# State-space layer, then sigmoid stick-breaking attention over prompt and paged samples

A Trainium2 kernel in Tile, and a series of changes to it. Each change is traced through the code, then its result is given.

The kernel runs a state-space layer over 2048 prompt columns and 8 sample columns, then an attention layer whose last phase is `phase_b2`. That phase walks 320 units from `plan_b2`: tensor forms scores in PSUM, scalar applies the sigmoid, vector runs a reversed product scan, vector and gpsimd multiply, and tensor transposes the weights, which scalar copies to `wT`. `vals` accumulates a group's one or two m in one `psO` bank, gates the result into a one-slot `y`, and leaves the second half of `y` and its store to `yT` to a deferred `gated` call in `rest`. `sample_vals` streams cached pages alongside, and `out_tiles` reads `yT` back for the output projection. Data dependencies and tile slots order the engines, and `OrderedCore` also keeps tensor and scalar in program order during this phase.

## The inputs

The reference program's inputs, by name, type and shape:

~~~text
x_prompt: float32 [1, 2048, 1024]
x_sample: float32 [8, 1, 1024]
c_prompt: float32 [1, 1024]
c_sample: float32 [8, 1024]
state_ssm_re: float32 [1, 8, 64, 64]
state_ssm_im: float32 [1, 8, 64, 64]
cache_k: float32 [160, 128, 16, 64]
cache_v: float32 [160, 128, 16, 64]
page_table: int32 [8, 16]
g_pre_a: float32 [1, 1024]
g_post_a: float32 [1, 1024]
w_mod_a: float32 [1, 1024, 3072]
b_mod_a: float32 [1, 3072]
w_in_a: float32 [1, 1024, 2048]
lam_re: float32 [1, 64, 64]
lam_im: float32 [1, 64, 64]
log_dt: float32 [1, 64]
bmat_re: float32 [1, 64, 64, 16]
bmat_im: float32 [1, 64, 64, 16]
cmat_re: float32 [1, 64, 16, 64]
cmat_im: float32 [1, 64, 16, 64]
d_skip: float32 [1, 1024]
w_glu: float32 [1, 1024, 1024]
b_glu: float32 [1, 1024]
w_out_a: float32 [1, 1024, 1024]
g_kv: float32 [1024]
w_mod_kv: float32 [1024, 2048]
b_mod_kv: float32 [2048]
w_kv: float32 [1024, 2048]
g_pre_b: float32 [1, 1024]
g_post_b: float32 [1, 1024]
w_mod_b: float32 [1, 1024, 3072]
b_mod_b: float32 [1, 3072]
w_in_b: float32 [1, 1024, 2048]
sb_bias: float32 [1, 16]
w_out_b: float32 [1, 1024, 1024]
~~~

## The kernel

This version passes the check below. Parts that the changes do not touch are left out, as marked.

~~~python
from contextlib import ExitStack
import numpy as np
import concourse.bass as bass
import concourse.tile as tile
from concourse import mybir
FT = mybir.dt.float32
FR = mybir.dt.float32r
BF = mybir.dt.bfloat16
I32 = mybir.dt.int32
AF = mybir.ActivationFunctionType
OP = mybir.AluOpType
PSUM = bass.MemoryType.PSUM
DRAM = bass.MemoryType.DRAM
D = 1024
SEQ = 2048
NS = 8
NG = 64
GC = 16
PS = 64
NH = 16
HD = 64
NPG = 16
KT = 8
NGP = NG // 2
CH = 256
NC1 = SEQ + NS
EPS = 1e-6
PW = 196
HS = 4
LAG = 3
GROUPS = ((3, 2), (7, 6), (5, 4), (1,), (0,))
OUT_STEPS = 15
def dram(ap, offset, dims):
    return bass.AP(tensor=ap.tensor, offset=ap.offset + offset, ap=[list(d) for d in dims])
class Ordered:
    def __init__(self, tc, engine):
        self.tc, self.engine = tc, engine
    def __getattr__(self, name):
        f = getattr(self.engine, name)
        def call(*a, **k):
            return self.tc.keep_in_program_order(f(*a, **k))
        return call
class OrderedCore:
    def __init__(self, tc, nc):
        self.nc = nc
        for n in ("tensor","scalar"):
            setattr(self, n, Ordered(tc, getattr(nc, n)))
    def __getattr__(self, name):
        return getattr(self.nc, name)
class Kern:
    def __init__(self, tc, ins, outs, scr):
        self.tc, self.nc, self.I, self.O, self.scr = tc, tc.nc, ins, outs, scr
    def mm(self, out, lhsT, rhs, start, stop):
        self.nc.tensor.matmul(out, lhsT, rhs, start=start, stop=stop, skip_group_check=True)
    def tr(self, out, in_):
        n = in_.shape[0]
        b = in_.start_partition()
        self.nc.tensor.transpose(out, in_, self.idf[b:b + n, b:b + n])
    def rsqrt(self, pool, ss, n, m, tag):
        nc = self.nc
        v = pool.tile([128, m], FT, tag=tag + "v", name="rsv")[:n]
        y = pool.tile([128, m], FT, tag=tag + "y", name="rsy")[:n]
        t = pool.tile([128, m], FT, tag=tag + "t", name="rst")[:n]
        nc.vector.tensor_scalar(v, ss, 1.0 / D, EPS, OP.mult, OP.add)
        nc.vector.tensor_scalar(y.bitcast(I32), v.bitcast(I32), -0.5, 1597463007.0, OP.mult, OP.add)
        for _ in range(3):
            nc.vector.scalar_tensor_tensor(t, y, -0.5, y, OP.mult, OP.mult)
            nc.vector.tensor_tensor(t, t, v, OP.mult)
            nc.vector.scalar_tensor_tensor(y, t, 1.5, y, OP.add, OP.mult)
        return y
    def pool(self, ctx, name, bufs=1, side="left"):
        return ctx.enter_context(self.tc.tile_pool(name=name, bufs=bufs, side=side, reuse_waits="tile"))
    def run(self):
        with ExitStack() as ctx:
            tc = self.tc
            self.turns, self.X, self.V, self.Q = {}, {}, {}, {}
            self.cp = ctx.enter_context(tc.tile_pool(name="cp", bufs=1))
            with ExitStack() as c:
                with tc.tile_pool(name="ps", bufs=2, space=PSUM) as self.ps:
                    self.nC = 2
                    self.consts()
                    self.rp = ctx.enter_context(tc.tile_pool(name="rp", bufs=3))
# ... lines 83 to 86 left out
                with tc.tile_pool(name="ps1", bufs=5, space=PSUM, reuse_waits="tile") as self.ps:
# ... lines 88 to 90 left out
            self.ps = ctx.enter_context(tc.tile_pool(name="ps2", bufs=2, space=PSUM, reuse_waits="tile"))
            self.phase_b2()
    def consts(self):
        nc, cp = self.nc, self.cp
        self.idf = cp.tile([128, 128], FT, name="idf")
# ... lines 96 to 98 left out
        sel = cp.tile([128, 32], FT, name="sel")
        sel2 = cp.tile([128, 32], FT, name="sel2")
# ... lines 101 to 104 left out
        self.sel4 = cp.tile([128, 4], FT, name="sel4")
        nc.vector.tensor_reduce(self.sel4, self.idf.rearrange("p (a b) -> p a b", a=4), axis=mybir.AxisListType.X, op=OP.add)
        self.idb = cp.tile([128, 128], BF, name="idb")
        nc.vector.tensor_copy(self.idb, self.idf)
        self.msk = cp.tile([128, 256], BF, name="msk")
# ... lines 110 to 112 left out
        self.zero = cp.tile([128, 1], FT, name="zero")
        nc.vector.memset(self.zero, 0.0)
        self.one = cp.tile([128, 1], FT, name="one")
        nc.vector.memset(self.one, 1.0)
    def psA(self):
        return self.ps.tile([128, 512], FT, tag="A", name="psA")
    def psB(self):
        return self.ps.tile([128, 2, 512], FT, tag="B", name="psB")
    def psC(self):
        return self.ps.tile([128, 512], FT, tag="C", name="psC", bufs=self.nC)
    def psZ(self):
        return self.ps.tile([128, 512], FT, tag="Z", name="psZ", bufs=2)
    def vectors(self, pool):
        nc, I = self.nc, self.I
        rows = pool.tile([112, 128], FT, name="vrows")
# ... lines 128 to 136 left out
        self.vT = self.cp.tile([128, 112], FT, name="vT")
        nc.vector.tensor_copy(self.vT, p[:, :112])
    def silu_c(self, pool):
        nc, I = self.nc, self.I
        c = pool.tile([72, 128], FT, name="crow")
        nc.sync.dma_start(c[0:8], dram(I["c_prompt"], 0, [[128, 8], [1, 128]]))
        nc.sync.dma_start(c[8:72], dram(I["c_sample"], 0, [[128, 64], [1, 128]]))
        sg = pool.tile([72, 128], FT, name="csig")
# ... lines 145 to 149 left out
        self.cT = self.cp.tile([128, KT, 32], FT, name="cT")
        nc.vector.memset(self.cT, 0.0)
        nc.vector.tensor_copy(self.cT[:, :, 0:9], p[:, :72].rearrange("p (n k) -> p k n", k=KT))
    def mod_wide(self, pool, w, c0, width, kparts):
# ... lines 154 to 157 left out
        for q in range(kparts):
            wt = pool.tile([128, step, width], FT, tag="mw", name="mw", bufs=4)
# ... lines 160 to 164 left out
        m = pool.tile([128, width], FT, tag="msb", name="msb")
# ... lines 166 to 171 left out
    def mod_finish(self, p, dst, f0, nf, b_mod, g, one):
        nc = self.nc
        d = dst[:, f0:f0 + nf, :]
        sh = [128, nf, 9]
        nc.vector.tensor_add(d, p, self.vT[:, b_mod + f0:b_mod + f0 + nf, None].to_broadcast(sh))
        if g is not None:
            gg = self.vT[:, g + f0:g + f0 + nf, None].to_broadcast(sh)
            nc.vector.scalar_tensor_tensor(d, d, one, gg, OP.add, OP.mult)
    def mod_tiles(self, kind, n):
        return [self.cp.tile([128, KT, 9], FT, name=f"mod_{kind}{i}") for i in range(n)]
    def mods_later(self, pool, todo):
        nc = self.nc
        jobs = [(j, f) for j in todo for f in range(KT)]
        def load(j, f):
# ... lines 186 to 188 left out
            for q in range(2):
                t = pool.tile([128, 4, 128], FT, tag="mw", name="mw", bufs=3)
# ... lines 191 to 193 left out
        def finish(m, j, f):
# ... lines 195 to 198 left out
            if gd is not None and f % 4 == 3:
# ... lines 200 to 202 left out
                r = self.rp.tile([128, 512], FT, tag="wraw", name="mrow")[:9]
# ... lines 204 to 207 left out
        for i, (j, f) in enumerate(jobs):
# ... lines 209 to 215 left out
            m = pool.tile([128, 128], FT, tag="msb", name="msb", bufs=2)
# ... lines 217 to 223 left out
    def s5_params(self, pool, pool2):
        nc, I, cp = self.nc, self.I, self.cp
        V = nc.vector
        n = [0]
        def t(shape=(128, NGP), dt=FT):
            n[0] += 1
            return pool.tile(list(shape), dt, name=f"s5t{n[0]}", tag=f"s5t{n[0]}")
# ... lines 231 to 235 left out
        raw = [pool.tile([32, 2048], FT, tag="s5raw", name="s5raw", bufs=4) for _ in range(4)]
# ... lines 237 to 243 left out
        for a in range(4):
            st = pool.tile([128, 128], FT, tag="s5h", name="s5h", bufs=4)
# ... lines 246 to 248 left out
        self.dcol = self.s5c.tile([64, NGP], FT, name="dcol")
# ... lines 250 to 258 left out
        MAGIC = 12582912.0
        def rnd(x, scale):
            k = t()
            V.tensor_scalar(k, x, scale, MAGIC, OP.mult, OP.add)
            V.tensor_scalar(k, k, MAGIC, None, OP.subtract)
            return k
# ... lines 265 to 310 left out
        W = t((128, 2, NGP))
        V.tensor_mul(W[:, 1], d1, sg)
        V.tensor_mul(W[:, 0], d2, sg)
        self.aP1 = self.s5c.tile([128, 2, NGP], FT, name="aP1")
# ... lines 315 to 332 left out
        PP = pool2.tile([128, NGP, PW], FT, name="PP")
# ... lines 334 to 410 left out
        self.h0S = self.s5c.tile([128, NS, NG], FT, name="h0S")
# ... lines 412 to 415 left out
        self.esamp = self.s5c.tile([128, 2, NGP, NS], FT, name="esamp")
        self.fin = self.s5c.tile([128, 2, NGP], FT, name="fin")
    def kpad_zero(self, pool):
        nc = self.nc
        zz = pool.tile([128, 112], FT, name="zz")
        nc.gpsimd.memset(zz, 0.0)
        self.kpad = self.scr("kpad", [NG, GC, 15, GC])
        nc.sync.dma_start(dram(self.kpad, 0, [[8 * 240, 128], [240, 8], [1, 112]]), zz[:, None, :].to_broadcast([128, 8, 112]))
    def s5_prep(self, gp):
        nc, sp = self.nc, self.sp
        V, G = nc.vector, nc.gpsimd
        tile_ = lambda shape, tag, bufs=1, dt=FT: sp.tile(shape, dt, tag=tag, name=tag, bufs=bufs)
        P = tile_([128, PW], "P", 3)
        nc.sync.dma_start(P, self.pd[:, gp])
        apr, api = P[:, 0:9], P[:, 9:18]
        C = P[:, 50:82].rearrange("p (r o) -> p r o", r=2)
        B = P[:, 18:50].rearrange("p (r c) -> p r c", r=2)
        w = P[:, 82:114].rearrange("p (r n) -> p r n", r=2)
        vr, vi = P[:, 114:130], P[:, 130:146]
        EP = tile_([128, 2, 8, 16], "EP")
# ... lines 436 to 458 left out
    def s5_mats(self, gp, P, EP, tab, F9):
        nc, sp = self.nc, self.sp
        V, G = nc.vector, nc.gpsimd
        tile_ = lambda shape, tag, bufs=1, dt=FT: sp.tile(shape, dt, tag=tag, name=tag, bufs=bufs)
# ... lines 463 to 473 left out
        T = tile_([128, 2, 128], "T", 2)
# ... lines 475 to 481 left out
    def s5_first(self, gp, P, wE, T, tab, F9):
        nc, sp = self.nc, self.sp
        V, G = nc.vector, nc.gpsimd
        tile_ = lambda shape, tag, bufs=1, dt=FT: sp.tile(shape, dt, tag=tag, name=tag, bufs=bufs)
        U = tile_([128, 2, 272], "U", 3)
# ... lines 487 to 511 left out
        S = tile_([128, 2, 272], "S", 2)
# ... lines 513 to 522 left out
    def s5_second(self, gp, T, U, F9, S):
        nc, sp = self.nc, self.sp
        yg = sp.tile([128, 2, 272], FT, tag="yg", name="yg", bufs=2)
# ... lines 526 to 534 left out
    def s5_states(self, pool):
# ... lines 536 to 538 left out
        ft = pool.tile([64, 128], FT, name="ft")
# ... lines 540 to 542 left out
        h0T = pool.tile([128, 2, NS, NGP], FT, name="h0T")
        for ri, nm in enumerate(("state_ssm_re", "state_ssm_im")):
            st = pool.tile([128, 2, 128], FT, tag="sst", name="s5h")
# ... lines 546 to 552 left out
        q1, q2 = pool.tile([128, NS, NGP], FT, name="q1"), pool.tile([128, NS, NGP], FT, name="q2")
        ar, ai = a[:, 0, None, :].to_broadcast(sh), a[:, 1, None, :].to_broadcast(sh)
        for ri, nm in enumerate(("s_ssm_re", "s_ssm_im")):
# ... lines 556 to 562 left out
            st = pool.tile([128, 2, 128], FT, tag="sst", name="sst")
            nc.scalar.activation(st, p[:, :256].rearrange("p (a b) -> p a b", a=2), AF.Copy)
            nc.sync.dma_start(dram(O[nm], 0, [[128, 128], [16384, 2], [1, 128]]), st)
    def split_w(self, pool, w, ncols, c0, width):
        nc = self.nc
        hi = pool.tile([128, KT, width], FR, tag="wh", name="wh", bufs=2)
        lo = pool.tile([128, KT, width], FR, tag="wl", name="wl", bufs=2)
        for q in range(2):
            raw = self.rp.tile([128, 4, width], FT, tag="wraw", name="wraw")
# ... lines 572 to 576 left out
    def fm(self, out, whi, wlo, cb, cols):
        n = 3 * KT
        i = 0
        for k in range(KT):
            for a, b in ((whi, 0), (whi, 1), (wlo, 0)):
                self.mm(out, a[:, k], self.h_part(cb, b, k, cols), i == 0, i == n - 1)
                i += 1
    def x_block(self, xp, xr, cb):
        nc, I = self.nc, self.I
        xt = []
        ss = xp.tile([128, 4], FT, tag="ss", name="ss", bufs=2)
        for i in range(4):
            j, H = 2 * cb + i // 2, i % 2
            x = xr.tile([128, D], FT, tag="x", name="x", bufs=4)
            nc.sync.dma_start(x, dram(I["x_prompt"], (H * 1024 + j) * D, [[8 * D, 128], [1, D]]))
            jk = xp.tile([128, D], BF, tag="h", name="jk", bufs=2)
# ... lines 593 to 598 left out
    def h_block(self, xp, cb, xt, sc, sh, ks):
        nc = self.nc
        for k in ks:
# ... lines 602 to 605 left out
            h = xp.tile([128, 512], FT, tag="h", name="h", bufs=2)
# ... lines 607 to 612 left out
    def h_part(self, cb, part, k, cols):
        t = self.h[cb][part]
        return t[k // 2][:, k % 2, cols] if cb < 2 else t[:, k, cols]
    def phase_a1(self):
# ... lines 617 to 624 left out
        with ExitStack() as c1:
            self.s5c = self.pool(c1, "s5c", side="right")
            self.dmask = self.s5c.tile([64, 16], FT, name="dmask")
# ... lines 628 to 631 left out
            self.h = [[[self.wr["w0"].tile([128, 2, 512], FR, tag=next(slots), name=f"h{cb}{g}") for _ in range(4)]
                       for g in "hl"] for cb in range(2)]
            W = lambda slot: self.split_w(wp, I["w_in_a"], 2 * D, slot * 128, 128)
            with ExitStack() as c2:
# ... lines 636 to 660 left out
                self.h += [[h23.tile([128, KT, n], FR, name=f"h{cb}{g}") for g in "hl"] for cb, n in ((2, 512), (3, 520))]
# ... lines 662 to 666 left out
                xs = xp.tile([128, D], FT, tag="x", name="xs", bufs=4)[:8]
# ... lines 668 to 676 left out
    def linear_u(self, ep, slot, w, cb):
        nc = self.nc
        fb = slot % 8
        for c0, n in (((0, 512),) if cb < 3 else ((0, 256), (256, 264))):
            p = self.psA()[:, :n]
            self.fm(p, w[0], w[1], cb, slice(c0, c0 + n))
            u = ep.tile([128, 512], FT, tag="u", name="u")
# ... lines 684 to 696 left out
    def linears(self, wp, ep, w):
        I = self.I
        W = lambda slot: self.split_w(wp, I["w_in_a"], 2 * D, slot * 128, 128)
# ... lines 700 to 746 left out
    def sample_cols(self, pool, xs, sc, sh, hhi, hlo, cols, extra=None):
        nc = self.nc
        ss = pool.tile([8, 1], FT, tag="sss", name="sss")
        nc.scalar.activation(self.rp.tile([128, D], BF, tag="wraw", name="jk")[:8], xs, AF.Square, accum_out=ss)
# ... lines 751 to 756 left out
        for s_, b_, hi, lo in ([(sc, sh, hhi, hlo)] + ([extra] if extra else [])):
            t = pool.tile([128, KT, 8], FT, tag="sct", name="sct")
# ... lines 759 to 762 left out
    def slots(self, slot):
        return [f"{slot}{g}{k}" for k in range(KT) for g in "hl"]
    def stage_w(self, slot, w, ncols, c0):
        nc = self.nc
        his, los = [], []
        for k in range(KT):
            his.append(self.wr[slot].tile([128, D], FR, tag=f"{slot}h{k}", name=f"{slot}h{k}"))
            los.append(self.wr[slot].tile([128, D], FR, tag=f"{slot}l{k}", name=f"{slot}l{k}"))
        self.W[slot] = his, los
        def load():
            for k in range(KT):
                for a in range(2):
                    raw = self.rp.tile([128, 512], FT, tag="wraw", name="wraw")
# ... lines 776 to 781 left out
    def load_w(self, *a):
        for _ in self.stage_w(*a):
            pass
    def fm_r(self, out, whi, wlo, c, hhi, hlo):
        n = 3 * KT
        i = 0
        for k in range(KT):
            for a, b in ((whi, hhi), (whi, hlo), (wlo, hhi)):
                self.mm(out, a[k][:, c], b[:, k], i == 0, i == n - 1)
                i += 1
    def tm_r(self, out, M, hhi, hlo, cols, whi, wlo):
        n = 3 * KT
        i = 0
        for k in range(KT):
            for a, b in ((hhi, whi), (hhi, wlo), (hlo, whi)):
                for h in range(2):
                    self.mm(out[h][:M], a[:, k, cols], b[k][:, h * 512:h * 512 + 512], i == 0, i == n - 1)
                i += 1
    def out_proj(self, xpool, M, yhi, ylo, cols, whi, wlo, x, G, dst):
# ... lines 801 to 805 left out
        ss = xpool.tile([128, 2], FT, tag="ss", name="ss")[:M]
        for h in range(2):
            jk = xpool.tile([128, 512], BF, tag="jk", name="jk")[:M]
# ... lines 809 to 811 left out
        for h in range(2):
            c = slice(h * 512, h * 512 + 512)
            xo = xpool.tile([128, 512], FT, tag="xo", name="xo")[:M]
# ... lines 815 to 817 left out
    def phase_a2(self, outer):
        nc, tc, I = self.nc, self.tc, self.I
        with ExitStack() as c2:
# ... lines 821 to 834 left out
            Ga = xp.tile([128, D], FT, name="Ga")
            nc.sync.dma_start(Ga, dram(self.gD, 0, [[0, 128], [1, D]]))
            bg = self.vo["b_glu"]
            def gate_in(H, jj):
                n = 264 if (H, jj) == (0, 0) else 256
                hi = gp.tile([128, KT, 264], FR, tag="ghi", name="ghi")
                lo = gp.tile([128, KT, 264], FR, tag="glo", name="glo")
                ts = []
                for k in range(KT):
                    t = gp.tile([128, 264], FT, tag="yg", name="yg", bufs=8)
# ... lines 845 to 852 left out
            for c, (H, jj) in enumerate(todo):
                n = 264 if c == 0 else 256
                yhi = yp.tile([128, KT, 264], FR, tag="yhi", name="yhi")
                ylo = yp.tile([128, KT, 264], FR, tag="ylo", name="ylo")
                hi, lo, ts = g
                for f in range(KT):
                    z = yp.tile([128, 264], FT, tag="z", name="z", bufs=2)
# ... lines 860 to 862 left out
                    sg = yp.tile([128, 264], FT, tag="sg", name="sg")[:, :n]
# ... lines 864 to 879 left out
                for q in range(2):
                    off = (H * 1024 + 2 * jj + q) * D
                    rows = [[8 * D, 128], [1, D]]
                    x = xp.tile([128, D], FT, tag="x", name="x", bufs=2)
# ... lines 884 to 890 left out
                if c == 0:
                    x, gs = (xp.tile([128, D], FT, tag="x", name="xs", bufs=2) for _ in range(2))
# ... lines 893 to 895 left out
    def load_cols(self, t, src, k, H, jj):
        nc = self.nc
        nc.sync.dma_start(t[:, 0:256].rearrange("p (q n) -> p q n", q=2),
                          dram(src, k * 128 * NC1 + 2 * jj * 256 + H * 128, [[NC1, 128], [256, 2], [1, 128]]))
        if (H, jj) == (0, 0):
            nc.sync.dma_start(t[:, 256:264], src[k * 128:k * 128 + 128, SEQ:NC1])
    def norm_rows(self, t):
        nc, xp = self.nc, self.xp
        xt = []
        ss = xp.tile([128, 2], FT, tag="ss", name="ss")
        for i in range(2):
            x = xp.tile([128, D], FT, tag="x", name="x", bufs=2)
            nc.sync.dma_start(x, self.x1[t * 256 + i * 128:t * 256 + i * 128 + 128])
            nc.scalar.activation(self.rp.tile([128, D], BF, tag="wraw", name="jk"), x, AF.Square, accum_out=ss[:, i:i + 1])
# ... lines 910 to 914 left out
    def norm_again(self, t):
        xt = [self.xp.tile([128, 4, 256], FT, tag="x", name="xn", bufs=2) for _ in range(2)]
        for a in range(2):
            self.nc.sync.dma_start(xt[a], dram(self.xnT, a * 512 * SEQ + t * 256, [[SEQ, 128], [128 * SEQ, 4], [1, 256]]))
        return xt
    def norm_cols(self, t, xt, mods, keep=None, kept=False):
        nc, xp, hp = self.nc, self.xp, self.hp
        sc, sh = mods
        hi, lo = (hp[t % 2].tile([128, KT, 264], FR, tag=f"{g}{t % 2}", name=f"{g}{t % 2}") for g in ("hi", "lo"))
        def go():
            for k in range(KT):
# ... lines 926 to 931 left out
                if keep:
                    o = keep.tile([128, 512], FT, tag="v", name="xn")[:, :256]
                    nc.scalar.activation(o, p, AF.Copy)
                    nc.sync.dma_start(self.xnT[k * 128:k * 128 + 128, t * 256:t * 256 + 256], o)
                h = xp.tile([128, 256], FT, tag="h", name="h", bufs=2)
# ... lines 937 to 940 left out
            if t == 1:
                xs = xp.tile([128, D], FT, tag="x", name="xs", bufs=2)[:8]
# ... lines 943 to 946 left out
    def phase_b1(self):
# ... lines 948 to 953 left out
        with ExitStack() as c:
# ... lines 955 to 960 left out
            def fm_block(f, n, h, w):
                p = self.psA()[:, :n]
                self.fm_r(p, *w, slice(f * 128, f * 128 + 128), *h)
                return p
            def parts_out(o, dst, f, t):
                for g in range(2):
                    if dst is self.kT:
                        d = dram(dst, (2 * f + g) * 128 * SEQ + t * 256, [[SEQ, HD], [HD * SEQ, 2], [1, 256]])
                    else:
                        d = dram(dst, (f * HD * 4 + g) * SEQ + t * 256, [[4 * SEQ, HD], [2 * SEQ, 2], [1, 256]])
                    nc.sync.dma_start(d, o[g * HD:g * HD + HD].bitcast(FT))
            def q_block(f, t, n, h):
                p = fm_block(f, n, h, self.W["w0"])
                o = op.tile([128, 2, 256], FR, tag="kq", name="kq")
                nc.scalar.activation(o[:, 0], p[:, :256], AF.Copy)
                nc.vector.tensor_sub(o[:, 1], p[:, :256], o[:, 0].bitcast(FT))
                parts_out(o, self.qT, f, t)
                if t == 1:
                    nc.vector.tensor_copy(scol[:, f], p[:, 256:264])
            def z_block(f, t, n, h):
                p = fm_block(f, n, h, self.W["w1"])
                z = op.tile([128, 264], FT, tag="kf", name="z")[:, :n]
                nc.scalar.activation(z, p, AF.Sigmoid)
                nc.vector.tensor_mul(z, z, p)
                nc.sync.dma_start(self.zbT[f * 128:f * 128 + 128, t * 256:t * 256 + 256], z[:, :256])
                if t == 1:
                    nc.sync.dma_start(self.zbT[f * 128:f * 128 + 128, SEQ:NC1], z[:, 256:264])
            def k_rows(f, t, kf):
                p = self.psC()
                for i in range(2):
                    self.tr(p[:, i * 128:i * 128 + 128], kf[:, i * 128:i * 128 + 128])
                pk = op.tile([128, 512], FT, tag="v", name="pk")[:, :256].rearrange("p (i f) -> p i f", i=2)
                nc.scalar.activation(pk, p[:, :256].rearrange("p (i f) -> p i f", i=2), AF.Copy)
                nc.sync.dma_start(dram(O["p_k"], t * 256 * D + f * 128, [[D, 128], [128 * D, 2], [1, 128]]), pk)
            late = []
            def k_block(f, t, n, h):
                p = fm_block(f, n, h, self.W["w0"])
                kf = op.tile([128, 264], FT, tag="kf", name="kf")
                nc.scalar.activation(kf[:, :n], p, AF.Copy)
                o = op.tile([128, 2, 256], FR, tag="kq", name="kq")
# ... lines 1001 to 1008 left out
            def v_block(i, t, h):
                M = 128 if i < 2 else 8
                p = [self.psA(), self.psA()]
                self.tm_r(p, M, *h, slice(i * 128, i * 128 + M), *self.W["w1"])
                for a in range(2):
                    v = op.tile([128, 512], FT, tag="v", name="v")[:M]
# ... lines 1015 to 1018 left out
            def sample_rows(dst):
                for half in range(2):
                    ps = self.psC()
                    for fi in range(4):
                        self.tr(ps[:8, fi * 128:fi * 128 + 128], scol[:, half * 4 + fi])
                    qo = op.tile([128, 512], FT, tag="v", name="qo")
                    nc.scalar.activation(qo[:8], ps[:8], AF.Copy)
                    nc.sync.dma_start(dram(dst, half * 512, [[D, 8], [1, 512]]), qo[:8])
            scol = hp1.tile([128, KT, 8], FT, name="scol")
# ... lines 1028 to 1033 left out
            def more():
                done[0] += 1
                while done[1] < total * done[0] // (13 * 16):
                    done[1] += 1
                    next(units, None)
# ... lines 1039 to 1084 left out
    def sample_setup(self):
        nc, I, cp = self.nc, self.I, self.cp
        self.pt = cp.tile([1, NS * NPG], I32, name="pt")
# ... lines 1088 to 1090 left out
        self.sbias = cp.tile([128, NH], FT, name="sbias")
        nc.sync.dma_start(self.sbias, dram(I["sb_bias"], 0, [[0, 128], [1, NH]]))
        self.scolb = cp.tile([128, 1], FT, name="scolb")
        nc.sync.dma_start(self.scolb, dram(I["sb_bias"], 0, [[0, 8], [1, 16], [1, 1]]))
        self.wsD = self.scr("wsD", [NS, 128, NPG * NH])
    def page(self, dst, cache, s, pg, c0, width):
        nc = self.nc
        ld, (r,) = nc.values_load_multi_w_load_instructions(
            self.pt[:, s * NPG + pg:s * NPG + pg + 1], engines=[mybir.EngineType.SP], min_val=0, max_val=self.npages - 1)
        if len(self.page_dmas) >= 8:
            info = mybir.DependencyInfo(mybir.DependencyClass.NoSync, mybir.DependencyReason.SCHED_ONLY)
            for i in ld:
                self.tc.add_manual_dep(i.ins, self.page_dmas[-8], info, reason="registers")
        d = nc.sync.dma_start(dst, cache[bass.ds(r, 1)].rearrange("a p h d -> (a p) (h d)")[:, c0:c0 + width])
        self.page_dmas.append(d.ins.name)
    def sample_keys(self, sp):
        nc, I = self.nc, self.I
        chain = iter(())
        for s in range(NS):
            zs = sp.tile([128, NPG, NH], FT, tag="zs", name="zs", bufs=2)
            for a in range(2):
                qb = sp.tile([128, 512], FT, tag="qb", name="qb")
                nc.sync.dma_start(qb, dram(self.qs, s * D + a * 512, [[0, 128], [1, 512]]))
                for pg in range(NPG):
                    kp = sp.tile([128, 512], FT, tag="kp", name="kp", bufs=3)
# ... lines 1116 to 1125 left out
    def sample_weights(self, sp, s, zs):
# ... lines 1127 to 1130 left out
        sg = sp.tile([128, 2, 128], FT, tag="sg", name="sg")
        nc.scalar.activation(sg, p[:, :256].rearrange("p (a t) -> p a t", a=2), AF.Sigmoid, scale=0.125, bias=self.scolb)
        c = sp.tile([128, 2, 129], FT, tag="c", name="c")
# ... lines 1134 to 1142 left out
        E = sp.tile([1, 24, NH], FT, tag="E", name="E")
# ... lines 1144 to 1149 left out
        for a in range(2):
            self.mm(p[:, a:a + 1], E[:, a * 8:a * 8 + 8].rearrange("p g h -> p (g h)"), self.one[:1], True, True)
        Ec = sp.tile([128, 2], FT, tag="Ec", name="Ec")
        nc.vector.tensor_copy(Ec, p[:, :2])
        for a in range(2):
            nc.vector.scalar_tensor_tensor(sg[:, a], c[:, a, 1:129], Ec[:, a:a + 1], sg[:, a], OP.mult, OP.mult)
        yield
        p = self.psC()
        for a in range(2):
            self.tr(p[:, a * 128:a * 128 + 128], sg[:, a])
        ws = sp.tile([128, NPG, NH], FT, tag="zs", name="ws", bufs=2)
        nc.scalar.activation(ws.rearrange("p g h -> p (g h)"), p[:, :256], AF.Copy)
        nc.sync.dma_start(self.wsD[s], ws.rearrange("p g h -> p (g h)"))
        yield
    def sample_vals(self, sp):
        nc, I = self.nc, self.I
        for r in range(2):
            W = sp.tile([128, 4, NPG * NH + 16], FT, tag="W", name="W")
            nc.gpsimd.memset(W[:, :, NPG * NH:], 0.0)
            nc.sync.dma_start(W[:, :, :NPG * NH], dram(self.wsD, r * 4 * 128 * 256, [[256, 128], [128 * 256, 4], [1, 256]]))
            for half in range(2):
                zb = sp.tile([128, 4, 4], FT, tag="zbs", name="zbs")
                nc.sync.dma_start(zb, dram(self.zbT, half * 512 * NC1 + SEQ + r * 4, [[NC1, 128], [128 * NC1, 4], [1, 4]]))
                p = self.psA()
                ahead = []
                for pg in range(NPG + 1):
                    if pg < NPG:
                        vps = [sp.tile([128, 512], FT, tag="vp", name="vp", bufs=8) for _ in range(4)]
                        for i in range(4):
                            self.page(vps[i], I["cache_v"], r * 4 + i, pg, half * 512, 512)
                        ahead.append(vps)
                    if pg:
                        vps = ahead.pop(0)
                        for i in range(4):
                            self.mm(p[i * 32:i * 32 + 32], W[:, i, (pg - 1) * 16:(pg + 1) * 16], vps[i], pg == 1, pg == NPG)
                    yield
                m = self.rp.tile([128, 8, HD], FT, tag="wraw", name="m")
                nc.vector.tensor_mul(m, p.rearrange("p (h d) -> p h d", h=8),
                                     self.sel[:, half * 8:half * 8 + 8, None].to_broadcast([128, 8, HD]))
                mf = m.rearrange("p h d -> p (h d)")
                p = self.psC()
                for k in range(4):
                    self.mm(p[:, k * 4:k * 4 + 4], mf[:, k * 128:k * 128 + 128], self.sel4, True, True)
                ys = sp.tile([128, 2, 16], FR, tag="ys", name="ys")
                nc.vector.tensor_mul(zb, zb, p[:, :16].rearrange("p (k s) -> p k s", k=4))
# ... lines 1195 to 1200 left out
    def rot(self, kind, shape, dt=FR):
        first, n = {"X": (0, 6), "V": (6, 3), "Q": (9, 2), "s": (11, 4), "y": (15, 1), "o": (0, 4)}[kind]
        i = self.turns.get(kind, 0)
        self.turns[kind] = i + 1
        return self.wr["w0"].tile(shape, dt, tag=self.slots("w0")[first + i % n], name=kind)
    def load_x(self, hp, half, width):
        for h in (2 * hp, 2 * hp + 1):
            t = self.rot("X", [128, 1024])
            self.nc.sync.dma_start(t[:, :width].bitcast(FT),
                                   dram(self.kT, h * 128 * SEQ + half * 1024, [[SEQ, 128], [1, width]]))
            self.X[h, half] = t
    def load_v(self, hp, half, width):
        t = self.rot("V", [128, 8, 128], FT)
        self.nc.sync.dma_start(t[:, :width // 128], dram(self.O["p_v"], half * 1024 * D + hp * 128,
                                                         [[D, 128], [128 * D, width // 128], [1, 128]]))
        self.V[hp, half] = t
    def load_q(self, hp, m):
        t = self.rot("Q", [128, 4, 256])
        for b in range(2):
            self.nc.sync.dma_start(t[b * HD:b * HD + HD].bitcast(FT),
                                   dram(self.qT, hp * HD * 4 * SEQ + m * 256, [[4 * SEQ, HD], [SEQ, 4], [1, 256]]))
        for a in range(2):
            self.Q[2 * hp + a, m] = (t[:, a], t[:, 2 + a])
    def plan_b2(self):
        us, jobs, qs, starts = [], [], {}, []
        for g in GROUPS:
            starts.append(len(us))
            for hp in range(NH // 2):
                for half in ((1, 0) if g[0] >= 4 else (0,)):
                    i0 = len(us)
                    for m in g:
                        for h in (2 * hp, 2 * hp + 1):
                            for par in ((None,) if half == m // 4 and m % 4 < 2 else range(2)):
                                qs.setdefault((hp, m), [len(us), 0])[1] = len(us)
                                us.append((hp, m, half, h, par, min((2 * m + (par is None or par) + 1) * 128 - half * 1024, 1024)))
                    jobs.append((hp, half, max(u[5] for u in us[i0:]), i0, len(us) - 1))
        return us, jobs, list(qs.items()), starts
    def phase_b2(self):
        nc = self.nc = OrderedCore(self.tc, self.nc)
        I, O = self.I, self.O
        self.yT = self.scr("yT", [2, D, NC1])
        X, V, Q = self.X, self.V, self.Q
        us, jobs, qs, starts = self.plan_b2()
        NU = len(us)
        with ExitStack() as c:
            rows = self.pool(c, "b3r", side="right")
            ap = self.pool(c, "b2a", side="right")
            c2 = c.enter_context(ExitStack())
            sp = self.pool(c2, "b2s", side="right")
            def score(u):
                hp, m, half, h, par, n = u
# ... lines 1252 to 1254 left out
                cc = ap.tile([128, 1028], FT, tag="cc", name="cc", bufs=3)
                bias = self.sbias[:, h:h + 1]
                if par is None:
                    for a in range(2):
                        q = slice(a * 128, a * 128 + 128)
                        L = n if a else n - 128
                        zz = self.psZ()[:, :n]
                        self.mm(zz, qq[:, q], x[:, :n], True, False)
                        self.mm(zz, ql[:, q], x[:, :n], False, False)
                        self.mm(zz[:, L - 128:n], self.idb, self.msk[:, :n - L + 128], False, True)
                        nc.scalar.activation(s[:, a * 512:a * 512 + n], zz, AF.Sigmoid, scale=0.125, bias=bias)
                    N = 2 * n + 2
# ... lines 1267 to 1284 left out
            def weigh(u, s, cc):
                hp, m, half, h, par, n = u
                own = n - n // 128 * 3 // 8 * 128
                if par is None:
                    for a in range(2):
                        rev = cc[:, a * (n + 1):a * (n + 1) + n][:, ::-1]
                        nc.vector.tensor_tensor_scan(rev, rev, zero.to_broadcast([128, n]), 1.0, OP.mult, OP.add)
                    w, v = s3(s, n), v3(cc, n, 1)
                    if half:
                        for a in range(2):
                            carry[h, m, a] = ap.tile([128, 1], FT, tag="car", name="car", bufs=12)
                            nc.vector.tensor_copy(carry[h, m, a], cc[:, a * (n + 1):a * (n + 1) + 1])
                    nc.vector.tensor_mul(w[:, :, :own], w[:, :, :own], v[:, :, :own])
                    if own < n:
                        nc.gpsimd.tensor_mul(w[:, :, own:], w[:, :, own:], v[:, :, own:])
                    return
                first = half or m < 4
                rev = cc[:, 0:n + 1][:, ::-1]
                nc.vector.tensor_tensor_scan(rev, rev, zero.to_broadcast([128, n + 1]),
                                             1.0 if first else carry.pop((h, m, par)), OP.mult, OP.add)
                if half:
                    carry[h, m, par] = ap.tile([128, 1], FT, tag="car", name="car", bufs=12)
                    nc.vector.tensor_copy(carry[h, m, par], cc[:, 0:1])
                nc.vector.tensor_mul(s[:, :own], s[:, :own], cc[:, 1:own + 1])
                if own < n:
                    nc.gpsimd.tensor_mul(s[:, own:n], s[:, own:n], cc[:, own + 1:n + 1])
            def back(u, s):
                hp, m, half, h, par, n = u
                if not par:
                    wT[h] = ap.tile([128, 8, 256], FT, tag="wT", name="wT", bufs=3)
                for a in ((0, 1) if par is None else (par,)):
                    nn = n - 128 if par is None and a == 0 else n
                    so = 512 * a if par is None else 0
                    for b in range(0, nn // 128, 4):
                        nb = min(4, nn // 128 - b)
                        p = self.psC()
                        for i in range(nb):
                            self.tr(p[:, i * 128:i * 128 + 128], s[:, so + (b + i) * 128:so + (b + i) * 128 + 128])
                        nc.scalar.activation(wT[h][:, b:b + nb, a * 128:a * 128 + 128],
                                             p[:, :nb * 128].rearrange("p (b q) -> p b q", b=nb), AF.Copy)
                if late:
                    late.pop()()
                if par != 0 and h % 2:
                    wt = wT[h - 1], wT[h]
                    late.append(lambda: vals(u, wt))
            def vals(u, wt):
                hp, m, half, h, par, n = u
                top = m >= 4 and half == 0
                new = not top and (hp, m // 2) not in o_
                if (hp, m // 2) not in o_:
                    o_.clear()
                    o_[hp, m // 2] = self.ps.tile([128, 512], FT, tag="O", name="psO", bufs=1)
                c1 = m % 2 * 256
                o = o_[hp, m // 2][:, c1:c1 + 256]
                v = V[hp, half]
                nk = n // 128
                for kt in range(nk):
                    c0 = 128 if kt == nk - 1 and (half or m < 4) else 0
                    for g in range(2):
                        self.mm(o[g * 64:g * 64 + 64, c0:], v[:, kt, g * 64:g * 64 + 64], wt[g][:, kt, c0:],
                                kt == 0 and new, half == 0 and kt == nk - 1)
                if half == 0:
                    y = self.rot("y", [128, 4, 256])[:, 0:2]
                    zb = zbs.pop((hp, m))
                    nc.vector.tensor_mul(zb, zb, o)
                    nc.scalar.activation(y[:, 0], zb, AF.Copy)
                    rest.append(lambda: gated(hp, m, zb, y))
            def gated(hp, m, zb, y):
                nc.vector.tensor_sub(y[:, 1], zb, y[:, 0].bitcast(FT))
                nc.sync.dma_start(dram(self.yT, hp * 128 * NC1 + m * 256, [[NC1, 128], [D * NC1, 2], [1, 256]]), y.bitcast(FT))
            def loads(i):
                while nx[0] < len(jobs):
                    hp, half, width, first, last = jobs[nx[0]]
                    if nx[0] >= 3 and jobs[nx[0] - 3][4] >= i or first > i + 24:
                        break
                    nx[0] += 1
                    self.load_x(hp, half, width)
                while nq[0] < len(qs):
                    (hp, m), (first, last) = qs[nq[0]]
                    if nq[0] >= 2 and qs[nq[0] - 2][1][1] >= i or first > i + 16:
                        break
                    nq[0] += 1
                    self.load_q(hp, m)
                while nv[0] < len(jobs):
                    hp, half, width, first, last = jobs[nv[0]]
                    if nv[0] >= 3 and jobs[nv[0] - 3][4] + LAG + 2 >= i or first > i + 20:
                        break
                    nv[0] += 1
                    self.load_v(hp, half, width)
            def flush(*gens):
                for g in gens:
                    for _ in g:
                        pass
            zero = self.ps.tile([128, 512], FT, tag="zero", name="zero", bufs=1)[:, 0:1]
            nc.vector.memset(zero, 0.0)
            carry, wT, o_, late, zbs, rest = {}, {}, {}, [], {}, []
            nx, nv, nq = [1], [1], [2]
            samples = self.sample_vals(sp)
            wload = self.stage_w("w1", I["w_out_b"], D, 0)
            first = {v[0]: k for k, v in qs}
            pend, scored = [], None
            ready, outs, left = [], iter(()), 0
            gi = -1
            sw = starts[2]
            for i, u in enumerate(us):
                hp, m, half, h, par, n = u
                if i in starts:
                    gi += 1
                    if gi >= 2:
                        left = sum(v[5] * (2 if v[4] is None else 1) for v, k in zip(us, range(NU))
                                   if starts[gi] <= k < (starts + [NU])[gi + 1])
                if i in first:
                    t = zbs[first[i]] = rows.tile([128, 256], FT, tag="zb", name="zb", bufs=4)
                    nc.sync.dma_start(t, self.zbT[hp * 128:hp * 128 + 128, m * 256:m * 256 + 256])
                s, cc = score(u)
                pend.append((u, s))
                loads(i + 1)
                if scored:
                    weigh(*scored)
                scored = u, s, cc
                if rest:
                    rest.pop()()
                if gi < 2:
                    if i * 72 // (sw - 8) < (i + 1) * 72 // (sw - 8):
                        next(samples, None)
                    if i % 8 == 5:
                        next(wload, None)
                    if i == sw - 1:
                        flush(samples, wload)
                        c2.close()
                        xp = self.pool(c, "b3x", side="right")
                        self.Gb = xp.tile([128, D], FT, name="Gb")
                        nc.sync.dma_start(self.Gb, dram(self.gD, 9 * D, [[0, 128], [1, D]]))
                        tiles = [16] + [2 * mm + a for mm in GROUPS[0] for a in range(2)]
                        outs, steps = self.out_tiles(rows, xp, tiles), OUT_STEPS * len(tiles)
                else:
                    if i == starts[gi] + 8:
                        t = [2 * mm + a for mm in GROUPS[gi - 1] for a in range(2)]
                        tiles.extend(t)
                        steps += OUT_STEPS * len(t)
                    cols = n * (2 if par is None else 1)
                    k = -(-steps * cols // left)
                    left -= cols
                    for _ in range(min(k, steps)):
                        next(outs, None)
                        steps -= 1
                if len(pend) > LAG:
                    back(*pend.pop(0))
            weigh(*scored)
            for x in pend:
                back(*x)
            late.pop()()
            for x in rest:
                x()
            tiles.extend(2 * GROUPS[-1][0] + a for a in range(2))
            tiles.append(None)
            flush(outs)
    def out_tiles(self, rows, xp, tiles):
        late = None
        while True:
            if not tiles:
                yield
                continue
            t = tiles.pop(0)
            if t is None:
                break
            M = 128 if t < 16 else 8
            y = [xp.tile([128, KT, M], FR, tag=f"o{a}{M}", name=f"o{a}{M}") for a in range(2)]
            for a in range(2):
                self.nc.sync.dma_start(y[a].bitcast(FT), dram(self.yT, a * D * NC1 + t * 128, [[NC1, 128], [128 * NC1, KT], [1, M]]))
            x = xp.tile([128, D], FT, tag="x", name="x", bufs=2)[:M]
            self.nc.sync.dma_start(x, self.x1[t * 128:t * 128 + M])
            G = self.Gb
            if M == 8:
                G = xp.tile([128, D], FT, tag="x", name="x", bufs=2)
                self.nc.sync.dma_start(G[:8], self.gD[1, 1:9])
            yield
            if late:
                next(late)
            yield
            if late:
                next(late, None)
            yield
            p = [self.psA(), self.psA()]
            whi, wlo = self.W["w1"]
            i = 0
            for k in range(KT):
                for a, b in ((0, whi), (0, wlo), (1, whi)):
                    for h in range(2):
                        self.mm(p[h][:M], y[a][:, k], b[k][:, h * 512:h * 512 + 512], i < 2, i >= 46)
                        i += 1
                    if i % 4 == 0 and i < 48:
                        yield
            late = self.out_end(rows, t, M, p, x, G)
            yield
        for _ in late:
            pass
    def out_end(self, rows, t, M, p, x, G):
        nc = self.nc
        dst = dram(self.O["y_prompt"], t * 128 * D, [[D, 128], [1, D]]) if M == 128 else dram(self.O["y_sample"], 0, [[D, 8], [1, D]])
        ss = rows.tile([128, 2], FT, tag="ss", name="ss")[:M]
        for h in range(2):
            jk = self.rp.tile([128, 512], BF, tag="wraw", name="jk")[:M]
            nc.scalar.activation(jk, p[h][:M], AF.Square, accum_out=ss[:, h:h + 1])
        yield
        nc.vector.tensor_add(ss[:, 0:1], ss[:, 0:1], ss[:, 1:2])
        rs = self.rsqrt(rows, ss[:, 0:1], M, 1, "rs")
        for h in range(2):
            c = slice(h * 512, h * 512 + 512)
            xo = self.rp.tile([128, 512], FT, tag="wraw", name="xo")[:M]
            nc.vector.scalar_tensor_tensor(xo, p[h][:M], rs, G[:M, c], OP.mult, OP.mult)
            nc.gpsimd.tensor_add(x[:, c], x[:, c], xo)
        nc.sync.dma_start(dst, x)
_INS = ['x_prompt', 'x_sample', 'c_prompt', 'c_sample', 'state_ssm_re', 'state_ssm_im', 'cache_k', 'cache_v',
# ... lines 1499 to 1501 left out
_OUTS = [('y_prompt', (1, SEQ, D)), ('y_sample', (NS, 1, D)), ('p_ssm_re', (1, 1, NG, PS)),
         ('p_ssm_im', (1, 1, NG, PS)), ('p_k', (1, SEQ, NH, HD)), ('p_v', (1, SEQ, NH, HD)),
         ('s_ssm_re', (1, NS, NG, PS)), ('s_ssm_im', (1, NS, NG, PS)), ('s_k', (NS, 1, NH, HD)),
         ('s_v', (NS, 1, NH, HD))]
def kernel(**inputs):
    import concourse.bacc as _bacc
# ... lines 1508 to 1510 left out
    for name in _INS:
        a = np.ascontiguousarray(inputs[name])
        arrays[f"in_{name}"] = a
        ins[name] = nc.dram_tensor(f"in_{name}", a.shape, mybir.dt.from_np(a.dtype), kind="ExternalInput").ap()
    for name, shape in _OUTS:
        outs[name] = nc.dram_tensor(f"out_{name}", shape, FT, kind="ExternalOutput").ap()
    with tile.TileContext(nc) as tc:
        def scr(name, shape, dt=FT):
            return tc.dram_tile(shape, dt, name=name)
# ... lines 1520 to 1523 left out
~~~

## The check

Each version is built for the chip and then run in the instruction-level simulator with its race detector on. The run must end, and the outputs must be finite and agree with the reference within bounds. A version can fail by a data race (a PSUM bank conflict among them), a semaphore race, a deadlock, NaN or inf, wrong values, a read of memory that it has not written, or a refusal by the build. The simulator fills memory that was never written with NaN and refuses most reads of bytes that still belong to an earlier tile. Tile gives a tile its slot at its first write; tiles of one tag take their slots in the order in which the code first writes them, while other ready work may be reordered; a deadlock over slots is found when the kernel is built.

## Change 1, to the kernel above

~~~diff
--- before.py
+++ after.py
@@ -43,7 +43,7 @@
 class OrderedCore:
     def __init__(self, tc, nc):
         self.nc = nc
-        for n in ("tensor","scalar"):
+        for n in ("tensor","gpsimd"):
             setattr(self, n, Ordered(tc, getattr(nc, n)))
     def __getattr__(self, name):
         return getattr(self.nc, name)
@@ -1236,8 +1236,7 @@
                     jobs.append((hp, half, max(u[5] for u in us[i0:]), i0, len(us) - 1))
         return us, jobs, list(qs.items()), starts
     def phase_b2(self):
-        nc = self.nc = OrderedCore(self.tc, self.nc)
-        I, O = self.I, self.O
+        nc, tc, I, O = self.nc, self.tc, self.I, self.O
         self.yT = self.scr("yT", [2, D, NC1])
         X, V, Q = self.X, self.V, self.Q
         us, jobs, qs, starts = self.plan_b2()
~~~

The change makes phase_b2 issue through the plain self.nc, so its tensor and scalar instructions are no longer kept in program order, and OrderedCore, now listing tensor and gpsimd, goes unused. Two things are to be checked: whether the start matmul of each psO bank still runs before the other m's unstarted matmuls there, and whether the single y slot and the wraw slots can always be released.

In a group of two m, all matmuls of one key `(hp, m // 2)` write one tile, `o_[hp, m // 2]`, a single bank; m = 1 and m = 0 stand in groups of their own and each get a new tile and start. In the pairs the odd m comes first, and only its first `kt == 0` matmul, once per g, carries start. Accesses to one bank of a tile depend on each other in code order, with or without `Ordered`. The TensorE page of the Trainium skill adds that matmuls complete in program order. So the even m finds cleared bits, overwrites once and then adds.

After the loop, `vals` of hp 6 and hp 7 write `y` before `for x in rest` issues `gated` of hp 5. Its `tensor_sub` reads only `zb` and `y[:, 0]`, both already produced. Nothing holds vector back, so the subtraction and store go first and the slot moves on; hp 6 and 7 follow likewise.

`rp` has 3 `wraw` slots. `jk` has no reader, `xo` is read by one gpsimd add, `m` by four matmuls; none of these needs another `wraw` tile. Dropping program order only removes edges, and each tag's first writes keep code order, so no circle closes.

Verdict: it passes the check.

Result: the version passed the check.

## Change 2, to the kernel above

~~~diff
--- before.py
+++ after.py
@@ -43,7 +43,7 @@
 class OrderedCore:
     def __init__(self, tc, nc):
         self.nc = nc
-        for n in ("tensor","scalar"):
+        for n in ("scalar","gpsimd"):
             setattr(self, n, Ordered(tc, getattr(nc, n)))
     def __getattr__(self, name):
         return getattr(self.nc, name)
@@ -1171,17 +1171,14 @@
                 zb = sp.tile([128, 4, 4], FT, tag="zbs", name="zbs")
                 nc.sync.dma_start(zb, dram(self.zbT, half * 512 * NC1 + SEQ + r * 4, [[NC1, 128], [128 * NC1, 4], [1, 4]]))
                 p = self.psA()
-                ahead = []
-                for pg in range(NPG + 1):
-                    if pg < NPG:
-                        vps = [sp.tile([128, 512], FT, tag="vp", name="vp", bufs=8) for _ in range(4)]
-                        for i in range(4):
-                            self.page(vps[i], I["cache_v"], r * 4 + i, pg, half * 512, 512)
-                        ahead.append(vps)
-                    if pg:
-                        vps = ahead.pop(0)
-                        for i in range(4):
-                            self.mm(p[i * 32:i * 32 + 32], W[:, i, (pg - 1) * 16:(pg + 1) * 16], vps[i], pg == 1, pg == NPG)
+                for pg in range(NPG):
+                    vps = []
+                    for s in range(4):
+                        vp = sp.tile([128, 512], FT, tag="vp", name="vp", bufs=8)
+                        self.page(vp, I["cache_v"], r * 4 + s, pg, half * 512, 512)
+                        vps.append(vp)
+                    for s in range(4):
+                        self.mm(p[s * 32:s * 32 + 32], W[:, s, pg * 16:pg * 16 + 32], vps[s], pg == 0, pg == NPG - 1)
                     yield
                 m = self.rp.tile([128, 8, HD], FT, tag="wraw", name="m")
                 nc.vector.tensor_mul(m, p.rearrange("p (h d) -> p h d", h=8),
~~~

The change keeps scalar and gpsimd instead of tensor and scalar in program order, and has sample_vals load each page in the step that multiplies it. Two things are to be checked: whether the psO matmul carrying start precedes every unstarted matmul in that bank, and whether each window W[:, s, pg * 16:pg * 16 + 32] meets its own page in vps with the eight vp slots freed in time.

Tensor is not in `("scalar","gpsimd")`, yet both m of a two-m group write one tile, `o_[hp, m // 2]`, in one bank. Accesses to one bank of a tile are dependencies in code order, and `kt == 0 and new` stands first for each g. Start therefore clears the bank's bits before the second m's columns are touched.

`W` has 16·16 + 16 = 272 columns, and pg = 15 takes 240 to 271, ending in the zeroed 16. `W[:, s]` holds sample r·4 + s, and `vps[s]` is page pg of that sample; the window equals the earlier `(pg - 1) * 16:(pg + 1) * 16` one step later. Each s writes its own 32-partition quadrant, with its own start at pg 0. A step takes four of eight `vp` slots, so step pg + 2 waits for step pg's four matmuls, which stand earlier in the code.

Scalar stays ordered, so hp 6's closing `y` write can stall it. The `tensor_sub` that frees the slot is on vector, which is free to pass. Gpsimd, ordered too, has no work between that write and the subtraction.

Verdict: it passes the check.

Result: the version passed the check.

## Change 3, on top of change 2

~~~diff
--- before.py
+++ after.py
@@ -32,21 +32,6 @@
 OUT_STEPS = 15
 def dram(ap, offset, dims):
     return bass.AP(tensor=ap.tensor, offset=ap.offset + offset, ap=[list(d) for d in dims])
-class Ordered:
-    def __init__(self, tc, engine):
-        self.tc, self.engine = tc, engine
-    def __getattr__(self, name):
-        f = getattr(self.engine, name)
-        def call(*a, **k):
-            return self.tc.keep_in_program_order(f(*a, **k))
-        return call
-class OrderedCore:
-    def __init__(self, tc, nc):
-        self.nc = nc
-        for n in ("scalar","gpsimd"):
-            setattr(self, n, Ordered(tc, getattr(nc, n)))
-    def __getattr__(self, name):
-        return getattr(self.nc, name)
 class Kern:
     def __init__(self, tc, ins, outs, scr):
         self.tc, self.nc, self.I, self.O, self.scr = tc, tc.nc, ins, outs, scr
@@ -1233,8 +1218,7 @@
                     jobs.append((hp, half, max(u[5] for u in us[i0:]), i0, len(us) - 1))
         return us, jobs, list(qs.items()), starts
     def phase_b2(self):
-        nc = self.nc = OrderedCore(self.tc, self.nc)
-        I, O = self.I, self.O
+        nc, tc, I, O = self.nc, self.tc, self.I, self.O
         self.yT = self.scr("yT", [2, D, NC1])
         X, V, Q = self.X, self.V, self.Q
         us, jobs, qs, starts = self.plan_b2()
@@ -1339,7 +1323,7 @@
                     c0 = 128 if kt == nk - 1 and (half or m < 4) else 0
                     for g in range(2):
                         self.mm(o[g * 64:g * 64 + 64, c0:], v[:, kt, g * 64:g * 64 + 64], wt[g][:, kt, c0:],
-                                kt == 0 and new, half == 0 and kt == nk - 1)
+                                kt == 0 and not top, half == 0 and kt == nk - 1)
                 if half == 0:
                     y = self.rot("y", [128, 4, 256])[:, 0:2]
                     zb = zbs.pop((hp, m))
@@ -1402,7 +1386,7 @@
                 if rest:
                     rest.pop()()
                 if gi < 2:
-                    if i * 72 // (sw - 8) < (i + 1) * 72 // (sw - 8):
+                    if i * 64 // (sw - 8) < (i + 1) * 64 // (sw - 8):
                         next(samples, None)
                     if i % 8 == 5:
                         next(wload, None)
@@ -1431,20 +1415,13 @@
             for x in pend:
                 back(*x)
             late.pop()()
-            for x in rest:
-                x()
+            rest.pop()()
             tiles.extend(2 * GROUPS[-1][0] + a for a in range(2))
-            tiles.append(None)
             flush(outs)
     def out_tiles(self, rows, xp, tiles):
         late = None
-        while True:
-            if not tiles:
-                yield
-                continue
+        while tiles:
             t = tiles.pop(0)
-            if t is None:
-                break
             M = 128 if t < 16 else 8
             y = [xp.tile([128, KT, M], FR, tag=f"o{a}{M}", name=f"o{a}{M}") for a in range(2)]
             for a in range(2):
~~~

The change removes OrderedCore, sets start in vals for every m that is not top, slows the samples pacing, runs one rest entry at the end, and stops out_tiles when tiles is empty. Two things are to be checked: whether each m's partial sum in psO survives the other m's start until its second half accumulates, and whether every gated call has run before out_tiles reads yT.

For `(7, 6)`, half 1 issues m = 7 into columns 256–511 of the `psO` bank, then m = 6 into columns 0–255. With `kt == 0 and not top` both start. The PSUM page of the Trainium skill says a start clears the written bits of the whole bank over its quadrants, so m = 6 clears those of m = 7. In half 0, m = 7 is `top`: its first matmul finds clear bits and overwrites the half-1 sum. m = 5 suffers the same. These values are wrong but finite, and outputs are compared only after the run.

The loop ends with `gated` of hp 5, m = 0 in `rest` and three units in `pend`. The closing `back` calls and `late.pop()()` append hp 6 and hp 7, making three entries. `rest.pop()()` runs only the last, hp 7.

Rows 640–895 of `yT`, columns 0–255, are never written. For t = 0 `out_tiles` loads eight 128-row blocks, two of them untouched and filled with NaN, so this fault is met first, during the run.

Verdict: it produces NaN or inf.

Result: the version produced NaN or inf.

~~~text
NonfiniteError: yT_24043 has 32768 nan elements, 25%
~~~

## Change 4, to the kernel above

~~~diff
--- before.py
+++ after.py
@@ -43,7 +43,7 @@
 class OrderedCore:
     def __init__(self, tc, nc):
         self.nc = nc
-        for n in ("tensor","scalar"):
+        for n in ("tensor", "vector", "scalar", "gpsimd"):
             setattr(self, n, Ordered(tc, getattr(nc, n)))
     def __getattr__(self, name):
         return getattr(self.nc, name)
@@ -1183,7 +1183,7 @@
                         for i in range(4):
                             self.mm(p[i * 32:i * 32 + 32], W[:, i, (pg - 1) * 16:(pg + 1) * 16], vps[i], pg == 1, pg == NPG)
                     yield
-                m = self.rp.tile([128, 8, HD], FT, tag="wraw", name="m")
+                m = sp.tile([128, 8, HD], FT, tag="m", name="m")
                 nc.vector.tensor_mul(m, p.rearrange("p (h d) -> p h d", h=8),
                                      self.sel[:, half * 8:half * 8 + 8, None].to_broadcast([128, 8, HD]))
                 mf = m.rearrange("p h d -> p (h d)")
@@ -1475,23 +1475,23 @@
                         i += 1
                     if i % 4 == 0 and i < 48:
                         yield
-            late = self.out_end(rows, t, M, p, x, G)
+            late = self.out_end(xp, t, M, p, x, G)
             yield
         for _ in late:
             pass
-    def out_end(self, rows, t, M, p, x, G):
+    def out_end(self, xp, t, M, p, x, G):
         nc = self.nc
         dst = dram(self.O["y_prompt"], t * 128 * D, [[D, 128], [1, D]]) if M == 128 else dram(self.O["y_sample"], 0, [[D, 8], [1, D]])
-        ss = rows.tile([128, 2], FT, tag="ss", name="ss")[:M]
+        ss = xp.tile([128, 2], FT, tag="ss", name="ss")[:M]
         for h in range(2):
-            jk = self.rp.tile([128, 512], BF, tag="wraw", name="jk")[:M]
+            jk = xp.tile([128, 512], BF, tag="jk", name="jk")[:M]
             nc.scalar.activation(jk, p[h][:M], AF.Square, accum_out=ss[:, h:h + 1])
         yield
         nc.vector.tensor_add(ss[:, 0:1], ss[:, 0:1], ss[:, 1:2])
-        rs = self.rsqrt(rows, ss[:, 0:1], M, 1, "rs")
+        rs = self.rsqrt(xp, ss[:, 0:1], M, 1, "rs")
         for h in range(2):
             c = slice(h * 512, h * 512 + 512)
-            xo = self.rp.tile([128, 512], FT, tag="wraw", name="xo")[:M]
+            xo = xp.tile([128, 512], FT, tag="xo", name="xo")[:M]
             nc.vector.scalar_tensor_tensor(xo, p[h][:M], rs, G[:M, c], OP.mult, OP.mult)
             nc.gpsimd.tensor_add(x[:, c], x[:, c], xo)
         nc.sync.dma_start(dst, x)
~~~

The change keeps tensor, vector, scalar and gpsimd all in program order in phase_b2 and moves m, ss, jk, xo and the rsqrt tiles from rp and rows to sp and xp. Two things are to be checked: whether xo's single slot passes between vector and gpsimd in the issued order, and whether each y slot's release by gated precedes, in every engine's order, work that waits for it.

In `out_end`, vector writes `xo` for h = 0, `nc.gpsimd.tensor_add(x[:, c], x[:, c], xo)` reads it, and vector then writes `xo` for h = 1. The reader stands before the next writer in the code, so the one slot changes hands in issued order.

The last group has two units per hp, and LAG is 3. The loop ends just after `vals` of hp 5 wrote `y` and put its `gated` in `rest`; `pend` holds h = 13, 14 and 15. The `back` of h = 14 runs `vals` of hp 6, the `back` of h = 15 follows, then `late.pop()()` runs `vals` of hp 7, and only then `for x in rest`.

The scalar write of hp 6's `y` needs the slot that hp 5's `y` holds. That is freed after hp 5's `tensor_sub`, which on vector stands behind hp 7's `nc.vector.tensor_mul(zb, zb, o)`. That multiply needs matmuls reading `wT[15]`, filled by scalar copies that stand behind hp 6's `y` write. The circle is closed and nothing moves.

Verdict: it deadlocks.

Result: the version deadlocked.

~~~text
DeadlockException: Deadlock detected!
Tile x_39994 (needed by I-39995, InstDMACopy from kernel.py::1456) is waiting for a slot of tag 'x' (without tag= or offset=, a tile's tag is its name) of pool 'b3x' (bufs=2); all of that tag's slots are held by x_39635, x_39911.
Tile y_39882 (needed by I-39884, InstActivation from kernel.py::41) is waiting for a slot of tag 'w0l7' of pool 'wr0' (bufs=1); all of that tag's slots are held by y_39855.
If the tiles on a line above must be live at the same time, raise bufs= for their tag or give some of them another tag.
  line 1517, in kernel: with tile.TileContext(nc) as tc:
~~~

## Change 5, to the kernel above

~~~diff
--- before.py
+++ after.py
@@ -43,7 +43,7 @@
 class OrderedCore:
     def __init__(self, tc, nc):
         self.nc = nc
-        for n in ("tensor","scalar"):
+        for n in ("tensor", "vector", "scalar", "gpsimd"):
             setattr(self, n, Ordered(tc, getattr(nc, n)))
     def __getattr__(self, name):
         return getattr(self.nc, name)
@@ -1183,7 +1183,7 @@
                         for i in range(4):
                             self.mm(p[i * 32:i * 32 + 32], W[:, i, (pg - 1) * 16:(pg + 1) * 16], vps[i], pg == 1, pg == NPG)
                     yield
-                m = self.rp.tile([128, 8, HD], FT, tag="wraw", name="m")
+                m = sp.tile([128, 8, HD], FT, tag="m", name="m")
                 nc.vector.tensor_mul(m, p.rearrange("p (h d) -> p h d", h=8),
                                      self.sel[:, half * 8:half * 8 + 8, None].to_broadcast([128, 8, HD]))
                 mf = m.rearrange("p h d -> p (h d)")
@@ -1433,9 +1433,11 @@
             weigh(*scored)
             for x in pend:
                 back(*x)
+                while rest:
+                    rest.pop(0)()
             late.pop()()
-            for x in rest:
-                x()
+            while rest:
+                rest.pop(0)()
             tiles.extend(2 * GROUPS[-1][0] + a for a in range(2))
             tiles.append(None)
             flush(outs)
@@ -1475,23 +1477,23 @@
                         i += 1
                     if i % 4 == 0 and i < 48:
                         yield
-            late = self.out_end(rows, t, M, p, x, G)
+            late = self.out_end(xp, t, M, p, x, G)
             yield
         for _ in late:
             pass
-    def out_end(self, rows, t, M, p, x, G):
+    def out_end(self, xp, t, M, p, x, G):
         nc = self.nc
         dst = dram(self.O["y_prompt"], t * 128 * D, [[D, 128], [1, D]]) if M == 128 else dram(self.O["y_sample"], 0, [[D, 8], [1, D]])
-        ss = rows.tile([128, 2], FT, tag="ss", name="ss")[:M]
+        ss = xp.tile([128, 2], FT, tag="ss", name="ss")[:M]
         for h in range(2):
-            jk = self.rp.tile([128, 512], BF, tag="wraw", name="jk")[:M]
+            jk = xp.tile([128, 512], BF, tag="jk", name="jk")[:M]
             nc.scalar.activation(jk, p[h][:M], AF.Square, accum_out=ss[:, h:h + 1])
         yield
         nc.vector.tensor_add(ss[:, 0:1], ss[:, 0:1], ss[:, 1:2])
-        rs = self.rsqrt(rows, ss[:, 0:1], M, 1, "rs")
+        rs = self.rsqrt(xp, ss[:, 0:1], M, 1, "rs")
         for h in range(2):
             c = slice(h * 512, h * 512 + 512)
-            xo = self.rp.tile([128, 512], FT, tag="wraw", name="xo")[:M]
+            xo = xp.tile([128, 512], FT, tag="xo", name="xo")[:M]
             nc.vector.scalar_tensor_tensor(xo, p[h][:M], rs, G[:M, c], OP.mult, OP.mult)
             nc.gpsimd.tensor_add(x[:, c], x[:, c], xo)
         nc.sync.dma_start(dst, x)
~~~

The change keeps four engines in program order in phase_b2, moves m and the out_end tiles to sp and xp, and empties rest after every closing back call. Two things are to be checked: whether gated for one y is always issued before the next vals writes the single y slot, and whether the one-slot xo, jk and ss tiles in xp are released in the order the engines need.

`back` closes a loop pass and runs at most one `vals`; the next pass calls `rest.pop()()` before its own `back`. The loop ends with one entry, `gated` of hp 5. The first closing `back`, h = 13, runs no `vals`, and the drain after it issues that entry. The second runs `vals` of hp 6 and drains it; `late.pop()()` runs hp 7 and the last drain follows. Each write of `y` thus has the previous `tensor_sub` and store ahead of it in the code, so the slot wait and the program orders on scalar and vector point the same way.

`out_tiles` makes `late` for one tile after its 48 matmuls, and finishes it with two `next` calls in the next tile before that tile makes its own. So `ss` and the `rsqrt` tiles see their last access before their next first write. `jk` has no reader. `xo` for h = 1 waits for the gpsimd add of h = 0, issued just before it. On these slots every wait looks back in the code. Tile 16 takes both `x` slots, so the next tile's `x` load waits for `late` steps that stand after it, but that load is on sync, which is not kept in program order, so no circle forms.

Verdict: it passes the check.

Result: the version passed the check.

## Change 6, on top of change 5

~~~diff
--- before.py
+++ after.py
@@ -1402,8 +1402,8 @@
                 if scored:
                     weigh(*scored)
                 scored = u, s, cc
-                if rest:
-                    rest.pop()()
+                while rest:
+                    rest.pop(0)()
                 if gi < 2:
                     if i * 72 // (sw - 8) < (i + 1) * 72 // (sw - 8):
                         next(samples, None)
@@ -1433,11 +1433,9 @@
             weigh(*scored)
             for x in pend:
                 back(*x)
-                while rest:
-                    rest.pop(0)()
             late.pop()()
-            while rest:
-                rest.pop(0)()
+            for x in rest:
+                x()
             tiles.extend(2 * GROUPS[-1][0] + a for a in range(2))
             tiles.append(None)
             flush(outs)
@@ -1465,9 +1463,11 @@
                 next(late)
             yield
             if late:
-                next(late, None)
+                next(late)
             yield
             p = [self.psA(), self.psA()]
+            if late:
+                next(late, None)
             whi, wlo = self.W["w1"]
             i = 0
             for k in range(KT):
@@ -1491,11 +1491,14 @@
         yield
         nc.vector.tensor_add(ss[:, 0:1], ss[:, 0:1], ss[:, 1:2])
         rs = self.rsqrt(xp, ss[:, 0:1], M, 1, "rs")
+        xo = xp.tile([128, D], FT, tag="xo", name="xo")[:M]
         for h in range(2):
             c = slice(h * 512, h * 512 + 512)
-            xo = xp.tile([128, 512], FT, tag="xo", name="xo")[:M]
-            nc.vector.scalar_tensor_tensor(xo, p[h][:M], rs, G[:M, c], OP.mult, OP.mult)
-            nc.gpsimd.tensor_add(x[:, c], x[:, c], xo)
+            nc.vector.scalar_tensor_tensor(xo[:, c], p[h][:M], rs, G[:M, c], OP.mult, OP.mult)
+        yield
+        for h in range(2):
+            c = slice(h * 512, h * 512 + 512)
+            nc.gpsimd.tensor_add(x[:, c], x[:, c], xo[:, c])
         nc.sync.dma_start(dst, x)
 _INS = ['x_prompt', 'x_sample', 'c_prompt', 'c_sample', 'state_ssm_re', 'state_ssm_im', 'cache_k', 'cache_v',
         'page_table', 'g_pre_a', 'g_post_a', 'w_mod_a', 'b_mod_a', 'w_in_a', 'lam_re', 'lam_im', 'log_dt',
~~~

The change empties rest in each loop pass but runs the closing rest entries only after the last vals, and splits out_end with a second yield and one full-width xo. Two things are to be checked: whether the three next(late) calls finish out_end without exhausting it early, and whether the closing vals calls can write the single y slot with all four engines kept in program order.

`out_end` now contains two `yield` lines. The first `next(late)` stops after the two `jk` activations, the second after both halves of `xo` are written, and `next(late, None)` runs the adds and the store and takes the default. Two plain calls meet two yields, so the generator finishes without being exhausted early.

The last pass ends with `back` of h = 12, which runs `vals` of hp 5 and leaves its `gated` in `rest`. `while rest:` sits earlier in the pass and does not see it. Then `for x in pend:` issues h = 13, h = 14 with `vals` of hp 6, and h = 15; `late.pop()()` issues `vals` of hp 7, and `for x in rest:` comes last.

One slot serves `y`. Scalar's write for hp 6 waits for hp 5's `tensor_sub`. Vector, in program order, holds that behind `nc.vector.tensor_mul(zb, zb, o)` of hp 7. This waits for matmuls on `wT[15]`, whose scalar copies from h = 15 are held behind hp 6's `y` write. Each step waits for the next and the last for the first, so the build finds a deadlock.

Verdict: it deadlocks.

Result: the version deadlocked.

~~~text
DeadlockException: Deadlock detected!
Tile x_39979 (needed by I-39980, InstDMACopy from kernel.py::1456) is waiting for a slot of tag 'x' (without tag= or offset=, a tile's tag is its name) of pool 'b3x' (bufs=2); all of that tag's slots are held by x_39622, x_39897.
Tile y_39868 (needed by I-39870, InstActivation from kernel.py::41) is waiting for a slot of tag 'w0l7' of pool 'wr0' (bufs=1); all of that tag's slots are held by y_39841.
If the tiles on a line above must be live at the same time, raise bufs= for their tag or give some of them another tag.
  line 1522, in kernel: with tile.TileContext(nc) as tc:
~~~
